# A change to a kernel

A Trainium2 kernel in Tile for eight cores. Each change is traced through the code before it is run; then its result is given, and at the end why.

## The inputs

From the reference program:

~~~python
D_MODEL = 1024
BATCH = 1
SEQ = 512
DEPTH = 1
GRID_W = 64
HEAD_DIM = 64
NA_HEADS = 8
NA_WIN_H = 8
NA_WIN_W = 16
GQA_HEADS = 8
GQA_KV_HEADS = 2
Q_BLOCK = 128
ROPE_THETA = 10000.0
PEER_HEADS = 8
PEER_NKEYS = 128
PEER_EXPERTS = PEER_NKEYS * PEER_NKEYS
PEER_QDIM = 256
PEER_HALF = PEER_QDIM // 2
PEER_TOPK = 16
PEER_CHUNK = 128
EPS = 1e-6
NA_WIDTH = NA_HEADS * HEAD_DIM
GQA_Q_WIDTH = GQA_HEADS * HEAD_DIM
GQA_KV_WIDTH = GQA_KV_HEADS * HEAD_DIM
IN_SPLITS = (NA_WIDTH, NA_WIDTH, NA_WIDTH, GQA_Q_WIDTH, GQA_KV_WIDTH, GQA_KV_WIDTH, D_MODEL, D_MODEL)
IN_WIDTH = sum(IN_SPLITS)
IN_SPLIT_POINTS = tuple(int(p) for p in np.cumsum(IN_SPLITS)[:-1])
kernel_name = "hybrid_natten_gqa_peer_encoder"
_drawn_inputs = setup_float32
def setup_float32(seed: int = 0) -> dict:
    key = jax.random.key(0)
    ks = jax.random.split(key, 16)
    f32 = jnp.float32
    nrm = lambda k, shape, scale: jax.random.normal(k, shape, f32) * scale
    return {
        "x": nrm(ks[0], (BATCH, SEQ, D_MODEL), 1.0),
        "norm1_g": 1.0 + nrm(ks[1], (DEPTH, D_MODEL), 0.1),
        "w_in": nrm(ks[2], (DEPTH, D_MODEL, IN_WIDTH), D_MODEL ** -0.5),
        "na_rpb": nrm(ks[3], (DEPTH, NA_HEADS, 2 * NA_WIN_H - 1, 2 * NA_WIN_W - 1), 0.5),
        "gqa_q_norm_g": 1.0 + nrm(ks[4], (DEPTH, HEAD_DIM), 0.1),
        "gqa_k_norm_g": 1.0 + nrm(ks[5], (DEPTH, HEAD_DIM), 0.1),
        "w_proj_a": nrm(ks[6], (DEPTH, NA_WIDTH, D_MODEL), NA_WIDTH ** -0.5),
        "w_proj_b": nrm(ks[7], (DEPTH, GQA_Q_WIDTH, D_MODEL), GQA_Q_WIDTH ** -0.5),
        "w_out": nrm(ks[8], (DEPTH, D_MODEL, D_MODEL), D_MODEL ** -0.5),
        "norm2_g": 1.0 + nrm(ks[9], (DEPTH, D_MODEL), 0.1),
        "peer_w_q": nrm(ks[10], (DEPTH, D_MODEL, PEER_HEADS * PEER_QDIM), D_MODEL ** -0.5),
        "peer_sub_keys": nrm(ks[11], (DEPTH, PEER_HEADS, 2, PEER_NKEYS, PEER_HALF), PEER_HALF ** -0.5),
        "peer_u": nrm(ks[12], (DEPTH, PEER_EXPERTS, D_MODEL), D_MODEL ** -0.5),
        "peer_v": nrm(ks[13], (DEPTH, PEER_EXPERTS, D_MODEL), PEER_HEADS ** -0.5),
        "norm_f_g": 1.0 + nrm(ks[14], (D_MODEL,), 0.1),
    }
def setup_float32(seed=0):
    import zlib
    import numpy as np
    out = dict(_drawn_inputs(seed))
    spreads = {}
    factors = {'gqa_q_norm_g': 4.656, 'gqa_k_norm_g': 4.395}
    for name, (base, spread) in spreads.items():
        noise = np.random.default_rng([zlib.crc32(name.encode()), seed]).standard_normal(out[name].shape)
        drawn = base * np.exp(spread * noise) if base else spread * noise
        out[name] = jnp.asarray(drawn.astype(out[name].dtype))
    for name, factor in factors.items():
        out[name] = (out[name] * factor).astype(out[name].dtype)
    return out
def setup_inputs():
    return {k: jnp.asarray(v).astype(jnp.bfloat16) for k, v in setup_float32(0).items()}
~~~

## The kernel

This version passes the check below. Parts that the changes do not touch are left out, as marked.

~~~python
import numpy as np
import ml_dtypes
from concourse import mybir
import concourse.bass as bass
from concourse.kernels.custom_comms.mesh import tile_mesh_alltoall_device, tile_mesh_allgather_device
BF = mybir.dt.bfloat16
F32 = mybir.dt.float32
U32 = mybir.dt.uint32
I32 = mybir.dt.int32
SYNC = mybir.DependencyInfo(mybir.DependencyClass.Sync, mybir.DependencyReason.DATA)
ALL = [list(range(8))]
A8 = ("core_a", "core_b", "hbm")
ACT = mybir.ActivationFunctionType
OP = mybir.AluOpType
AX = mybir.AxisListType
NEG = -1e30
EPS = 1e-6
# ... lines 18 to 25 left out
def _tables():
# ... lines 27 to 40 left out
    cb = np.concatenate([np.eye(128, dtype=np.float32), np.ones((128, 128), np.float32), iota, msk], 1)
    return np.ascontiguousarray(rope, dtype=np.float32), cb.astype(bf)
def kernel(tc, ins, outs):
    nc = tc.nc
    V, S, T, P = nc.vector, nc.scalar, nc.tensor, nc.gpsimd
    rope_np, cb_np = _tables()
    rope_d = nc.inline_tensor(rope_np, name="ropetab")
    cb_d = nc.inline_tensor(cb_np, name="cbtab")
    pid = nc.sync.partition_id()
    kvo = (pid // 4) * 64
    with (
# ... lines 52 to 57 stand in the diff
        cur = {"k": 0, "a": 0, "w": 0, "q": 0, "u": 0}
        K0 = 16384
        base = {"k": 0, "t": K0, "u": K0 + 32768, "q": K0 + 65536, "w": K0 + 98304, "a": K0 + 131072}
        def mk(name, shape, dt, reg, at=None):
            n = int(np.prod(shape[1:])) * esz[dt]
            n = (n + 31) // 32 * 32
            if at is None:
                at = cur[reg]
                cur[reg] += n
            MX[reg] = max(MX.get(reg, (0, '')), (at + n, name))
            return sb.tile(shape, dt, name=name, tag=name, offset=base[reg] + at)
        def tp(name):
            return ps.tile([128, 1024], BF, name=name, tag="tp", bufs=2)
        def mm(name):
            return ps.tile([128, 512], F32, name=name, tag="mm", bufs=6)
        def bcast(ap, shape):
            return ap.to_broadcast(shape)
        cb = mk("cb", [128, 448], BF, "k")
        ident, ones, iota, wmask = cb[:, 0:128], cb[:, 128:256], cb[:, 256:384], cb[:, 384:448]
        identf = mk("identf", [128, 128], F32, "k")
        onesf = mk("onesf", [128, 128], F32, "k")
        gro = mk("gro", [24, 128], BF, "k")
        gcol = mk("gcol", [128, 24], F32, "k")
        g1f, g2f, gff = gcol[:, 0:8], gcol[:, 8:16], gcol[:, 16:24]
        iou = mk("iou", [128, 128], U32, "k")
        code = mk("code", [128, 80], U32, "k")
        keys = mk("keys", [128, 2, 128], BF, "k")
# ... lines 85 to 90 stand in the diff
        whi = mk("whi", [128, 8, 640], BF, "a")
        wlo = mk("wlo", [128, 8, 128], BF, "a")
        ropet = mk("ropet", [128, 2, 4, 64], F32, "a")
        gqk = mk("gqk", [128, 2, 64], BF, "a")
        ropeC = mk("ropeC", [128, 4, 2, 64], F32, "a")
# ... lines 96 to 211 stand in the diff
            gsw = gqk[:, j, :].rearrange("p (s h i) -> p s h i", s=2, h=2)
            for h in range(2):
                for s in range(2):
                    P.tensor_tensor(
# ... lines 216 to 313 stand in the diff
        V.tensor_copy(xownT[:].rearrange("p n t -> p (n t)"), t[:, 0:512])
        t = tp("kt")
# ... lines 316 to 375 stand in the diff
        a_c = cur["a"]
        cur["a"] = 24576
        rtt = {}
        for ch in range(2):
            rtt[ch] = dict(
                sc=rt(f"sc{ch}", [128, 4, 128], U32), tmp=rt(f"tmp{ch}", [128, 4, 128], F32),
# ... lines 382 to 385 left out
        for ch in range(2):
            cur["a"] = (40960, a_c)[ch]
            rtt[ch].update(
                v16=rt(f"v16{ch}", [128, 4, 16], F32), i16=rt(f"i16{ch}", [128, 4, 16], U32), if16=rt(f"if16{ch}", [128, 4, 16], BF),
                bs=rt(f"bs{ch}", [128, 2, 16], F32), ab=rt(f"ab{ch}", [128, 2, 2, 16], U32),
                abf=rt(f"abf{ch}", [128, 4, 16], BF), oh=rt(f"oh{ch}", [128, 64, 16], BF), pr=rt(f"pr{ch}", [128, 64, 16], BF),
                ij=rt(f"ij{ch}", [128, 4, 16], BF), gg=rt(f"gg{ch}", [128, 2, 16], BF), dif=rt(f"dif{ch}", [128, 2, 16], F32),
                th=rt(f"th{ch}", [128, 2, 16], F32), dn=rt(f"dn{ch}", [128, 2, 16], F32), z=rt(f"z{ch}", [128, 2], F32),
# ... lines 394 to 406 stand in the diff
            v = d["v16"]
            for g in range(4):
                V.max(v[:, g, 0:8], scf[:, g, :])
                V.match_replace(d["tmp"][:, g, :], v[:, g, 0:8], scf[:, g, :], -3e38)
                V.max(v[:, g, 8:16], d["tmp"][:, g, :])
            V.tensor_scalar(d["i16"][:], v[:].bitcast(U32), 127, None, OP.bitwise_and)
# ... lines 413 to 434 left out
            V.tensor_tensor(d["pr"][:].rearrange("p (g k) a -> p g k a", g=4), d["oh"][:].rearrange("p (g k) a -> p g k a", g=4),
                            d["if16"][:].unsqueeze(2).to_broadcast([128, 4, 16, 16]), OP.mult)
            with nc.allow_low_precision("exact integers below 128"):
                V.tensor_reduce(d["ij"][:].rearrange("p g k -> p (g k)"), d["pr"][:], AX.X, OP.add)
            V.tensor_scalar(d["dn"][:], d["th"][:], -1.0, 1.0, OP.mult, OP.add)
            V.reciprocal(d["dn"][:], d["dn"][:])
            V.scalar_tensor_tensor(d["th"][:], d["th"][:], 1.0, d["dn"][:], OP.add, OP.mult)
# ... lines 442 to 447 stand in the diff
                    src = d["gg"][:, m, :] if q == 2 else d["ij"][:, m * 2 + q, :]
                    T.transpose(t[0:16, (q * 2 + m) * 128:(q * 2 + m + 1) * 128], src, ident)
            V.tensor_copy(d["snd"][:], t[0:16, 0:768].rearrange("p (q s t) -> p s q t", q=3, s=8))
# ... lines 451 to 469 stand in the diff
                pz = mm(f"pact{i}")
# ... lines 471 to 485 stand in the diff
        fin = []
        for c in range(2):
            fin.append(dict(
                x2=mk(f"x2{c}", [128, 8, 32], F32, "a", at=1024 + c * 4096), sq=mk(f"fsq{c}", [128, 8, 32], BF, "a", at=2048 + c * 4096),
                rs=mk(f"frs{c}", [128, 32], F32, "a", at=2560 + c * 4096), ys=mk(f"ys{c}", [128, 256], BF, "a", at=2688 + c * 4096),
                x2g=mk(f"x2g{c}", [128, 8, 32], F32, "a", at=3200 + c * 4096), rv=mk(f"frv{c}", [128, 32], F32, "a", at=4224 + c * 4096),
# ... lines 492 to 504 stand in the diff
                    n = n2 * 2 + nn
                    for i in range(16):
                        T.matmul(po[:, nn * 256:(nn + 1) * 256], lhsT=vt[i // 4][:, i % 4, n * 128:(n + 1) * 128], rhs=h[:, i, :], start=(i == 0), stop=(i == 15))
                (V.tensor_copy if n2 % 2 == 0 else S.copy)(
                    osend[ch][:, :, n2 * 2:n2 * 2 + 2, :], po[:].rearrange("p (n s t) -> p s n t", n=2, s=8))
            tile_mesh_alltoall_device(tc, orv[ch][:], osend[ch][:].rearrange("p s n t -> p s (n t)"), replica_groups=ALL)
        def finish(ch):
# ... lines 512 to 514 left out
            for r in range(8):
                T.matmul(pr[:, 0:256], lhsT=ident, rhs=orv[ch][:, r, :], start=(r == 0), stop=(r == 7))
            V.tensor_tensor(f["x2"][:], pr[:, 0:256].rearrange("p (n t) -> p n t", n=8), x1T[:, :, ts], OP.add)
            S.activation(f["sq"][:], f["x2"][:], ACT.Square)
            V.tensor_tensor(f["x2g"][:], f["x2"][:], gff.unsqueeze(2).to_broadcast([128, 8, 32]), OP.mult)
            p2 = mm(f"pf{ch}")
# ... lines 521 to 527 stand in the diff
                q, nn = n // 2, n % 2
                T.transpose(t[q * 32:(q + 1) * 32, nn * 128:(nn + 1) * 128], yl[ch][:, n, :], ident, tile_position=(0, q * 32))
            V.tensor_copy(f["ys"][:], t[:, 0:256])
            tile_mesh_allgather_device(tc, yr[ch][:], f["ys"][:], "R P F -> S P R F", replica_groups=ALL)
# ... lines 532 to 538 stand in the diff
~~~

## The check

Each version is built for the chip and then run in the instruction-level simulator with its race detector on. The run must end, and the outputs must be finite and agree with the reference within bounds. A version can fail by a data race, a semaphore race, a deadlock, NaN or inf, wrong values, a read of memory that it has not written, or a refusal by the build. The simulator fills memory that was never written with NaN and refuses most reads of bytes that still belong to an earlier tile. Tile gives a tile its slot at its first write; tiles of one tag take their slots in the order in which the code first writes them, while other ready work may be reordered; a deadlock over slots is found when the kernel is built.

## Change 1, to the kernel above

~~~diff
--- before.py
+++ after.py
@@ -52,6 +52,7 @@
         tc.sbuf_pool(name="sb", bufs=1) as sb,
         tc.psum_pool(name="ps", bufs=1) as ps,
         tc.tile_pool(name="dr", bufs=1, space=bass.MemoryType.DRAM) as dr,
+        tc.manual_schedule(),
     ):
         esz = {BF: 2, F32: 4, U32: 4, I32: 4}
         MX = {}
@@ -85,6 +86,7 @@
         KT = mk("KT", [128, 2, 128], BF, "k")
         x1T = mk("x1T", [128, 8, 64], F32, "k")
         xownT = mk("xownT", [128, 8, 64], BF, "k")
+        xown = mk("xown", [64, 1024], BF, "k")
         x = mk("x", [128, 4, 1024], BF, "a")
         xT = mk("xT", [128, 8, 512], BF, "a")
         wr = mk("wr", [128, 8, 640], BF, "a")
@@ -96,116 +98,112 @@
         ropeS = mk("ropeS", [128, 4, 2, 64], F32, "a")
         T2 = mk("T2", [128, 14, 64], BF, "a")
         zrow = mk("zrow", [128, 128], BF, "a")
+        wab = mk("wab", [128, 8, 1024], BF, "w")
+        wout = mk("wout", [128, 8, 1024], BF, "w")
+        un = [mk(f"un{i}", [128, 4, 1024], BF, "u") for i in range(4)]
+        uT = sb.tile([128, 8, 2048], BF, name="uT", tag="uT", offset=base["t"])
+        wq = mk("wq", [128, 8, 256], BF, "q")
+        dum = mk("dum", [128, 8], F32, "k")
+        zd = dr.tile([15, 8192], BF, name="zd")
         xin = ins["x"][0].rearrange("(a p) d -> p a d", p=128)
         w_in = ins["w_in"][0].rearrange("(n p) c -> p n c", p=128)
-        for a in range(2):
-            nc.sync.dma_start(out=x[:, 2 * a:2 * a + 2, :], in_=xin[:, 2 * a:2 * a + 2, :])
-        nc.scalar.dma_start(out=cb[:], in_=cb_d[:, :])
+        u_in = ins["peer_u"][0].rearrange("(i p) d -> p i d", p=128)
+        v_in = ins["peer_v"][0].rearrange("(i p) d -> p i d", p=128)
+        D = nc.sync.dma_start
+        def wload(lo, n, off):
+            D(out=wr[:, :, lo:lo + n], in_=w_in[:, :, bass.ds(off, n)])
+        D(out=x[:, 0, :], in_=xin[:, 0, :])
+        D(out=cb[:], in_=cb_d[:, :])
+        for a in range(1, 4):
+            D(out=x[:, a, :], in_=xin[:, a, :])
         for j, g in enumerate((ins["norm1_g"][0], ins["norm2_g"][0], ins["norm_f_g"])):
-            nc.scalar.dma_start(out=gro[j * 8:j * 8 + 8, :], in_=g.rearrange("(n p) -> n p", p=128))
+            D(out=gro[j * 8:j * 8 + 8, :], in_=g.rearrange("(n p) -> n p", p=128))
         P.memset(zrow[0:15, :], NEG)
-        nc.scalar.dma_start(out=zrow[0:15, 48:79], in_=ins["na_rpb"][0, 0])
-        nc.sync.dma_start(out=wr[:, :, 192:256], in_=w_in[:, :, bass.ds(pid * 64 + 1536, 64)])
-        for j in range(2):
-            nc.sync.dma_start(out=wr[:, :, 256 + 64 * j:320 + 64 * j], in_=w_in[:, :, bass.ds(kvo + 2048 + 128 * j, 64)])
-        for j in (2, 0, 1):
-            nc.sync.dma_start(out=wr[:, :, 64 * j:64 * j + 64], in_=w_in[:, :, bass.ds(pid * 64 + 512 * j, 64)])
-        zd = dr.tile([15, 8192], BF, name="zd")
-        nc.scalar.dma_start(out=zd[:, :].rearrange("x (r s) -> x r s", s=128), in_=zrow[0:15, :].unsqueeze(1).to_broadcast([15, 64, 128]))
-        nc.scalar.dma_start(out=ropet[:], in_=rope_d[:, :, :, :])
-        nc.scalar.dma_start(out=gqk[:, 0, :], in_=ins["gqa_q_norm_g"][0:1, :].to_broadcast([128, 64]))
-        nc.scalar.dma_start(out=gqk[:, 1, :], in_=ins["gqa_k_norm_g"][0:1, :].to_broadcast([128, 64]))
+        D(out=zrow[0:15, 48:79], in_=ins["na_rpb"][0, 0])
+        wload(192, 64, pid * 64 + 1536)
+        wload(256, 64, kvo + 2048)
+        wload(320, 64, kvo + 2176)
+        wload(128, 64, pid * 64 + 1024)
+        D(out=zd[:, :].rearrange("x (r s) -> x r s", s=128), in_=zrow[0:15, :].unsqueeze(1).to_broadcast([15, 64, 128]))
+        D(out=ropet[:], in_=rope_d[:, :, :, :])
+        D(out=gqk[:, 0, :], in_=ins["gqa_q_norm_g"][0:1, :].to_broadcast([128, 64]))
+        D(out=gqk[:, 1, :], in_=ins["gqa_k_norm_g"][0:1, :].to_broadcast([128, 64]))
+        wload(0, 64, pid * 64)
+        wload(64, 64, pid * 64 + 512)
         for rr in range(2):
-            nc.scalar.dma_start(
+            D(
                 out=T2[64 * rr:64 * rr + 64, :, :],
                 in_=zd[1 - rr:15 - rr, 63:8191].rearrange("x (c s) -> c x s", s=127)[:, :, 0:64],
             )
-        for j in range(2):
-            wlast = nc.sync.dma_start(out=wr[:, :, 384 + 128 * j:512 + 128 * j], in_=w_in[:, :, bass.ds(pid * 128 + 2304 + 1024 * j, 128)])
-        xown = mk("xown", [64, 1024], BF, "k")
-        wab = mk("wab", [128, 8, 1024], BF, "w")
-        wout = mk("wout", [128, 8, 1024], BF, "w")
-        u_in = ins["peer_u"][0].rearrange("(i p) d -> p i d", p=128)
-        v_in = ins["peer_v"][0].rearrange("(i p) d -> p i d", p=128)
-        un = [mk(f"un{i}", [128, 4, 1024], BF, "u") for i in range(4)]
-        wq = mk("wq", [128, 8, 256], BF, "q")
-        def late_loads(after):
-            first = nc.sync.dma_start(out=xown[:], in_=ins["x"][0, bass.ds(pid * 64, 64), :])
-            tc.add_manual_dep(first.ins, after.ins.name, SYNC, reason="load order")
-            nc.sync.dma_start(out=wab[0:64], in_=ins["w_proj_a"][0].rearrange("(r p) d -> p r d", p=64))
-            nc.sync.dma_start(out=wab[64:128], in_=ins["w_proj_b"][0].rearrange("(r p) d -> p r d", p=64))
-            nc.sync.dma_start(out=wout[:], in_=ins["w_out"][0].rearrange("(n p) d -> p n d", p=128))
-            nc.sync.dma_start(out=keys[:], in_=ins["peer_sub_keys"][0, 0].rearrange("p n c -> n p c"))
-            nc.sync.dma_start(out=wq[:], in_=ins["peer_w_q"][0].rearrange("(n p) c -> p n c", p=128))
-            for i in range(4):
-                nc.sync.dma_start(out=un[i][:], in_=u_in[:, 4 * i:4 * i + 4, :])
+        wload(384, 128, pid * 128 + 2304)
+        wload(512, 128, pid * 128 + 3328)
+        D(out=un[0][:], in_=u_in[:, 0:4, :])
+        D(out=wab[0:64], in_=ins["w_proj_a"][0].rearrange("(r p) d -> p r d", p=64))
+        D(out=wab[64:128], in_=ins["w_proj_b"][0].rearrange("(r p) d -> p r d", p=64))
+        D(out=xown[:], in_=ins["x"][0, bass.ds(pid * 64, 64), :])
+        D(out=keys[:], in_=ins["peer_sub_keys"][0, 0].rearrange("p n c -> n p c"))
+        D(out=wq[:], in_=ins["peer_w_q"][0].rearrange("(n p) c -> p n c", p=128))
+        V.memset(dum[:], 0.0)
+        V.memset(onesf[:], 1.0)
+        S.activation(dum[:], dum[:], ACT.Exp)
         P.iota(iou[:], [[1, 128]], base=0, channel_multiplier=0)
         P.iota(code[:, 0:64], [[16, 8], [1, 8]], base=0, channel_multiplier=0)
         P.iota(code[:, 64:72], [[1, 8]], base=8, channel_multiplier=0)
         P.iota(code[:, 72:80], [[16, 8]], base=128, channel_multiplier=0)
-        V.memset(onesf[:], 1.0)
         V.tensor_copy(identf[:], ident)
-        def rsqrt(y, v, tmp):
+        def rsqrt_steps(y, v, tmp):
             yi, ti = y.bitcast(I32), tmp.bitcast(U32)
-            V.tensor_scalar(ti, v.bitcast(U32), 1, None, OP.logical_shift_right)
-            V.tensor_scalar(yi, tmp.bitcast(I32), -1.0, float(0x5F3759DF), OP.mult, OP.add)
+            out = [
+                lambda: V.tensor_scalar(ti, v.bitcast(U32), 1, None, OP.logical_shift_right),
+                lambda: V.tensor_scalar(yi, tmp.bitcast(I32), -1.0, float(0x5F3759DF), OP.mult, OP.add),
+            ]
             for _ in range(3):
-                V.tensor_tensor(tmp, y, y, OP.mult)
-                V.scalar_tensor_tensor(tmp, tmp, -0.5, v, OP.mult, OP.mult)
-                V.scalar_tensor_tensor(y, tmp, 1.5, y, OP.add, OP.mult)
-        Ta = base["a"]
+                out += [
+                    lambda: V.tensor_tensor(tmp, y, y, OP.mult),
+                    lambda: V.scalar_tensor_tensor(tmp, tmp, -0.5, v, OP.mult, OP.mult),
+                    lambda: V.scalar_tensor_tensor(y, tmp, 1.5, y, OP.add, OP.mult),
+                ]
+            return out
+        def weave(main, fill):
+            fill = list(fill)
+            for m in main:
+                m()
+                if fill:
+                    fill.pop(0)()
+            for f in fill:
+                f()
         ssq = mk("ssq", [128, 4], F32, "k")
         sqj = mk("sqj", [128, 1024], BF, "a", at=26624)
-        for a in range(4):
-            S.activation(sqj[:], x[:, a, :], ACT.Square, accum_out=ssq[:, a:a + 1])
         rstd = mk("rstd", [128, 4], F32, "k")
         vv = mk("vv", [128, 8], F32, "k")
         vt_ = mk("vt_", [128, 8], F32, "k")
-        V.tensor_scalar(vv[:, 0:4], ssq[:], 1.0 / 1024, EPS, OP.mult, OP.add)
-        rsqrt(rstd[:], vv[:, 0:4], vt_[:, 0:4])
+        for a in range(4):
+            t = tp(f"xt{a}")
+            for n in range(8):
+                T.transpose(t[:, n * 128:(n + 1) * 128], x[:, a, n * 128:(n + 1) * 128], ident)
+            V.tensor_copy(xT[:, :, a * 128:(a + 1) * 128], t[:].rearrange("p (n t) -> p n t", n=8))
+            S.activation(sqj[:], x[:, a, :], ACT.Square, accum_out=ssq[:, a:a + 1])
         gtp = tp("gtp")
         T.transpose(gtp[:, 0:24], gro[:], ident[0:24, 0:24])
         V.tensor_copy(gcol[:], gtp[:, 0:24])
-        for a in range(4):
-            t = tp(f"xt{a}")
-            for n in range(8):
-                T.transpose(t[:, n * 128:(n + 1) * 128], x[:, a, n * 128:(n + 1) * 128], ident)
-            (V.tensor_copy if a % 2 == 0 else S.copy)(xT[:, :, a * 128:(a + 1) * 128], t[:].rearrange("p (n t) -> p n t", n=8))
-        for n in range(8):
-            V.tensor_scalar(whi[:, n, 192:384], wr[:, n, 192:384], g1f[:, n:n + 1], None, OP.mult)
-            V.scalar_tensor_tensor(wlo[:, n, :], wr[:, n, 192:320], g1f[:, n:n + 1], whi[:, n, 192:320], OP.mult, OP.subtract)
-        for n in range(8):
-            V.tensor_scalar(whi[:, n, 0:192], wr[:, n, 0:192], g1f[:, n:n + 1], None, OP.mult)
-        for n in range(8):
-            wscale = V.tensor_scalar(whi[:, n, 384:640], wr[:, n, 384:640], g1f[:, n:n + 1], None, OP.mult)
-        late_loads(wscale)
+        def wsc(lo, hi, n):
+            return lambda: V.tensor_scalar(whi[:, n, lo:hi], wr[:, n, lo:hi], g1f[:, n:n + 1], None, OP.mult)
         dgo = cur["a"]
         dg = mk("dg", [128, 4, 128], F32, "a")
         Rb = mk("Rb", [128, 512], F32, "a")
-        rbp = mm("rbp")
+        def wl(n):
+            return lambda: V.scalar_tensor_tensor(wlo[:, n, :], wr[:, n, 192:320], g1f[:, n:n + 1], whi[:, n, 192:320], OP.mult, OP.subtract)
+        def dgs(a):
+            return lambda: V.tensor_scalar(dg[:, a, :], identf[:], rstd[:, a:a + 1], None, OP.mult)
+        pre = [lambda: V.tensor_scalar(vv[:, 0:4], ssq[:], 1.0 / 1024, EPS, OP.mult, OP.add)]
+        pre += rsqrt_steps(rstd[:], vv[:, 0:4], vt_[:, 0:4])
+        weave([f for n in range(8) for f in (wsc(192, 320, n), wl(n))], pre)
         for a in range(4):
-            V.tensor_scalar(dg[:, a, :], identf[:], rstd[:, a:a + 1], None, OP.mult)
-            T.matmul(rbp[:, a * 128:(a + 1) * 128], lhsT=onesf[:], rhs=dg[:, a, :], start=True, stop=True)
-        S.copy(Rb[:], rbp[:])
-        Vt = mk("Vt", [128, 4, 128], BF, "a")
-        qk32 = mk("qk32", [128, 4, 2, 64], F32, "a")
-        for a in range(4):
-            pp = mm(f"nat{a}")
-            for n in range(8):
-                T.matmul(pp[:, 0:128].rearrange("p (a b) -> p a b", b=64), lhsT=xT[:, n, a * 128:(a + 1) * 128], rhs=whi[:, n, 128:512].rearrange("p (a b) -> p a b", b=192)[:, :, 0:64], start=(n == 0), stop=(n == 7))
-            for n in range(8):
-                T.matmul(pp[:, 128:256], lhsT=xT[:, n, a * 128:(a + 1) * 128], rhs=whi[:, n, 192:320], start=(n == 0), stop=False)
-                T.matmul(pp[:, 128:256], lhsT=xT[:, n, a * 128:(a + 1) * 128], rhs=wlo[:, n, :], start=False, stop=(n == 7))
-            S.activation(Vt[:, a, :], pp[:, 0:128], ACT.Copy, scale=rstd[:, a:a + 1])
-            V.tensor_copy(qk32[:, a], pp[:, 128:256].rearrange("p (a d) -> p a d", a=2))
-        qaT = mk("qaT", [64, 512], BF, "a")
-        kaT = mk("kaT", [64, 512], BF, "a")
-        send1 = mk("send1", [128, 8, 192], BF, "a")
-        pq = mm("pqk")
+            dgs(a)()
         for n in range(8):
-            T.matmul(pq[:], lhsT=whi[:, n, 0:128], rhs=xT[:, n, :], start=(n == 0), stop=(n == 7))
-        V.scalar_tensor_tensor(qaT[:], pq[0:64, :], 0.125, Rb[0:64, :], OP.mult, OP.mult)
-        V.tensor_tensor(kaT[:], pq[64:128, :], Rb[64:128, :], OP.mult)
+            V.tensor_scalar(whi[:, n, 320:384], wr[:, n, 320:384], g1f[:, n:n + 1], None, OP.mult)
+        for n in range(8):
+            V.tensor_scalar(whi[:, n, 128:192], wr[:, n, 128:192], g1f[:, n:n + 1], None, OP.mult)
         CS = [128, 4, 64]
         for j in range(2):
             P.tensor_tensor(ropeC[:, :, j, :], ropet[:, 0], gqk[:, j, :].unsqueeze(1).to_broadcast(CS), OP.mult)
@@ -216,98 +214,180 @@
                         ropeS[:, :, j, s * 32 + h * 16:s * 32 + h * 16 + 16],
                         ropet[:, 1, :, s * 32 + h * 16:s * 32 + h * 16 + 16],
                         gsw[:, s, 1 - h, :].unsqueeze(1).to_broadcast([128, 4, 16]), OP.mult)
-        AO = 0
-        sq32 = mk("sq32", [128, 8, 64], F32, "a", at=AO)
-        qn = mk("qn", [128, 8, 64], F32, "a", at=AO + 2048)
-        t1 = mk("t1", [128, 8, 64], F32, "a", at=AO + 4096)
-        t2 = mk("t2", [128, 8, 64], F32, "a", at=AO + 6144)
+        P.tensor_tensor(T2[:], T2[:], wmask.unsqueeze(1).to_broadcast([128, 14, 64]), OP.add)
+        T2f = T2[:].rearrange("p x w -> p (x w)")
+        Vt = mk("Vt", [128, 4, 128], BF, "a")
+        nat = mm("nat")
+        for a in range(4):
+            ns = slice(a * 128, (a + 1) * 128)
+            for n in range(8):
+                T.matmul(nat[:, ns], lhsT=xT[:, n, ns], rhs=whi[:, n, 192:320], start=(n == 0), stop=False)
+                T.matmul(nat[:, ns], lhsT=xT[:, n, ns], rhs=wlo[:, n, :], start=False, stop=(n == 7))
+        rbp = mm("rbp")
+        for a in range(4):
+            T.matmul(rbp[:, a * 128:(a + 1) * 128], lhsT=onesf[:], rhs=dg[:, a, :], start=True, stop=True)
+        S.copy(Rb[:], rbp[:])
+        vps = mm("vps")
+        for a in range(4):
+            ns = slice(a * 128, (a + 1) * 128)
+            for n in range(8):
+                T.matmul(vps[:, ns].rearrange("p (a b) -> p a b", b=64), lhsT=xT[:, n, ns], rhs=whi[:, n, 128:512].rearrange("p (a b) -> p a b", b=192)[:, :, 0:64], start=(n == 0), stop=(n == 7))
+        for a in range(4):
+            S.activation(Vt[:, a, :], vps[:, a * 128:(a + 1) * 128], ACT.Copy, scale=rstd[:, a:a + 1])
+        qaT = mk("qaT", [64, 512], BF, "a")
+        kaT = mk("kaT", [64, 512], BF, "a")
+        qk32 = mk("qk32", [128, 4, 2, 64], F32, "a")
+        send1 = mk("send1", [128, 8, 192], BF, "a")
+        sq32 = mk("sq32", [128, 8, 64], F32, "a", at=0)
+        qn = mk("qn", [128, 8, 64], F32, "a", at=2048)
+        t1 = mk("t1", [128, 8, 64], F32, "a", at=4096)
+        t2 = mk("t2", [128, 8, 64], F32, "a", at=6144)
         ms = mk("ms", [128, 4, 2], F32, "k")
         r2 = mk("r2", [128, 4], F32, "k")
+        msf = ms[:].rearrange("p a j -> p (a j)")
         qkv = qk32[:].rearrange("p a j d -> p (a j) d")
-        V.tensor_tensor(sq32[:], qkv, qkv, OP.mult)
-        V.tensor_reduce(ms[:].rearrange("p a j -> p (a j)"), sq32[:], AX.X, OP.add)
-        V.scalar_tensor_tensor(r2[:], rstd[:], 1.0 / 64, rstd[:], OP.mult, OP.mult)
-        V.tensor_tensor(ms[:], ms[:], r2[:].unsqueeze(2).to_broadcast([128, 4, 2]), OP.mult)
-        V.tensor_scalar(vv[:], ms[:].rearrange("p a j -> p (a j)"), EPS, None, OP.add)
-        rsqrt(ms[:].rearrange("p a j -> p (a j)"), vv[:], vt_[:])
-        V.tensor_tensor(ms[:], ms[:], rstd[:].unsqueeze(2).to_broadcast([128, 4, 2]), OP.mult)
-        V.tensor_tensor(qn[:], qkv, ms[:].rearrange("p a j -> p (a j)").unsqueeze(2).to_broadcast([128, 8, 64]), OP.mult)
-        V.tensor_tensor(t1[:], qn[:], ropeC[:].rearrange("p a j d -> p (a j) d"), OP.mult)
-        qv = qn[:].rearrange("p b (s h i) -> p (b s) h i", s=2, h=2)
+        natv = nat[:].rearrange("p (b d) -> p b d", d=64)
+        pq = mm("pqk")
+        for n in range(8):
+            T.matmul(pq[:], lhsT=whi[:, n, 0:128], rhs=xT[:, n, :], start=(n == 0), stop=(n == 7))
+        S.copy(qk32[:].rearrange("p a j d -> p (a j d)"), nat[:])
+        qv = qk32[:].rearrange("p a j (s h i) -> p (a j s) h i", s=2, h=2)
         sv = ropeS[:].rearrange("p a j (s h i) -> p (a j s) h i", s=2, h=2)
         tv = t2[:].rearrange("p b (s h i) -> p (b s) h i", s=2, h=2)
-        for h in range(2):
-            P.tensor_tensor(tv[:, :, h, :], qv[:, :, 1 - h, :], sv[:, :, h, :], OP.mult)
-        V.tensor_tensor(t1[:], t1[:], t2[:], OP.add)
-        r32 = t1[:].rearrange("p (a j) d -> p a j d", j=2)
+        P.tensor_tensor(tv[:, :, 0, :], qv[:, :, 1, :], sv[:, :, 0, :], OP.mult)
+        V.tensor_scalar(whi[:, 0, 0:128], wr[:, 0, 0:128], g1f[:, 0:1], None, OP.mult)
+        for n in range(1, 8):
+            V.tensor_scalar(whi[:, n, 0:128], wr[:, n, 0:128], g1f[:, n:n + 1], None, OP.mult)
+        V.scalar_tensor_tensor(r2[:], rstd[:], 1.0 / 64, rstd[:], OP.mult, OP.mult)
+        V.tensor_tensor(sq32[:], qkv, qkv, OP.mult)
+        V.tensor_reduce(msf, sq32[:], AX.X, OP.add)
+        chain = [
+            lambda: V.tensor_tensor(ms[:], ms[:], r2[:].unsqueeze(2).to_broadcast([128, 4, 2]), OP.mult),
+            lambda: V.tensor_scalar(vv[:], msf, EPS, None, OP.add),
+        ] + rsqrt_steps(msf, vv[:], vt_[:]) + [
+            lambda: V.tensor_tensor(ms[:], ms[:], rstd[:].unsqueeze(2).to_broadcast([128, 4, 2]), OP.mult),
+        ]
+        fill = [
+            lambda: V.tensor_tensor(t1[:], qkv, ropeC[:].rearrange("p a j d -> p (a j) d"), OP.mult),
+            lambda: V.tensor_tensor(tv[:, :, 1, :], qv[:, :, 0, :], sv[:, :, 1, :], OP.mult),
+            lambda: V.tensor_tensor(t1[:], t1[:], t2[:], OP.add),
+            lambda: V.scalar_tensor_tensor(qaT[:], pq[0:64, :], 0.125, Rb[0:64, :], OP.mult, OP.mult),
+            lambda: V.tensor_tensor(kaT[:], pq[64:128, :], Rb[64:128, :], OP.mult),
+        ]
+        weave(chain, fill)
+        V.tensor_tensor(qn[:], t1[:], msf.unsqueeze(2).to_broadcast([128, 8, 64]), OP.mult)
+        r32 = qn[:].rearrange("p (a j) d -> p a j d", j=2)
         X1 = mk("X1", [128, 4, 2, 64], BF, "a")
         X2 = mk("X2", [128, 4, 2, 64], BF, "a")
         X3 = mk("X3", [128, 4, 64], BF, "a")
         V.tensor_copy(X1[:, :, 0, :], r32[:, :, 0, :])
         V.tensor_copy(X2[:, :, 0, :], r32[:, :, 1, :])
-        S.copy(X2[:, :, 1, :], r32[:, :, 1, :])
         V.tensor_tensor(X1[:, :, 1, :], r32[:, :, 0, :], X1[:, :, 0, :], OP.subtract)
         V.tensor_tensor(X3[:], r32[:, :, 1, :], X2[:, :, 0, :], OP.subtract)
         X1T = mk("X1T", [128, 512], BF, "a")
         X2T = mk("X2T", [128, 512], BF, "a")
         X3T = mk("X3T", [64, 512], BF, "a")
+        Pm = [mk(f"Pm{i}", [128, 4, 512], BF, "a", at=16384 + i * 4096) for i in range(2)]
+        PT = [mk(f"PT{i}", [128, 4, 4, 128], BF, "a", at=8192 + i * 4096) for i in range(2)]
+        nmx = mk("nmx", [128, 2, 4], F32, "k")
+        nms = mk("nms", [128, 2, 4], F32, "k")
+        sm = mk("sm", [128, 4, 2], F32, "k")
+        yn = mk("yn", [128, 4, 128], BF, "a", at=26624)
+        spt = {}
+        def score(at, j):
+            sp = spt[at, j] = mm(f"s{at}{j}")
+            js = slice(j * 128, (j + 1) * 128)
+            if at == 0:
+                T.matmul(sp[:], lhsT=qaT[:, js], rhs=kaT[:], start=True, stop=False)
+                T.matmul(sp[:], lhsT=ident, rhs=T2f[:, (6 - 2 * j) * 64:(14 - 2 * j) * 64], start=False, stop=True)
+            else:
+                T.matmul(sp[:], lhsT=X1T[:, js], rhs=X2T[:], start=True, stop=False)
+                T.matmul(sp[:], lhsT=X1T[0:64, js], rhs=X3T[:], start=False, stop=True)
+        def smx(at, j):
+            sp = spt[at, j]
+            sc = 1.0 if at == 0 else 0.125
+            V.tensor_reduce(nmx[:, at, j:j + 1], sp[:], AX.X, OP.max)
+            V.tensor_scalar(nms[:, at, j:j + 1], nmx[:, at, j:j + 1], -sc, None, OP.mult)
+            S.activation(Pm[at][:, j, :], sp[:], ACT.Exp, bias=nms[:, at, j:j + 1], scale=sc, accum_out=sm[:, j, at:at + 1])
+        def ptr(at, jj):
+            t = tp(f"pt{at}{jj}")
+            for j in range(2):
+                for k in range(4):
+                    T.transpose(t[:, (j * 4 + k) * 128:(j * 4 + k + 1) * 128], Pm[at][:, 2 * jj + j, k * 128:(k + 1) * 128], ident)
+            (V.tensor_copy if jj == 0 else S.copy)(PT[at][:, 2 * jj:2 * jj + 2].rearrange("p j k q -> p (j k q)"), t[:])
+        def av(at, py):
+            for j in range(4):
+                for k in range(4):
+                    T.matmul(py[:, j * 64:j * 64 + 64], lhsT=PT[at][:, j, k, :], rhs=Vt[:, k, at * 64:at * 64 + 64], start=(k == 0), stop=(k == 3))
+        def norm_y(at, py):
+            V.reciprocal(sm[:, :, at], sm[:, :, at])
+            V.tensor_tensor(yn[:, :, at * 64:at * 64 + 64], py[:, 0:256].rearrange("p (j d) -> p j d", d=64),
+                            sm[:, :, at:at + 1].to_broadcast([128, 4, 64]), OP.mult)
+        uev = [0]
+        def u_tile(i, eng):
+            t = tp(f"ut{i}")
+            for n in range(8):
+                T.transpose(t[:, n * 128:(n + 1) * 128], un[i // 4][:, i % 4, n * 128:(n + 1) * 128], ident)
+            (S.copy if eng else V.tensor_copy)(uT[:, :, i * 128:(i + 1) * 128], t[:].rearrange("p (n e) -> p n e", n=8))
+        gt = [mk(f"gt{gi}", [128, 512], F32, "a", at=(24576, dgo)[gi]) for gi in range(2)]
+        def gate(gi):
+            pg = mm(f"pg{gi}")
+            for n in range(8):
+                T.matmul(pg[:], lhsT=whi[:, n, 384 + gi * 128:512 + gi * 128], rhs=xT[:, n, :], start=(n == 0), stop=(n == 7))
+            V.tensor_tensor(gt[gi][:], pg[:], Rb[:], OP.mult)
+            S.activation(send1[:, :, 64 + gi * 64:128 + gi * 64], gt[gi][:].rearrange("p (s t) -> p s t", s=8), ACT.Tanh, scale=0.5)
+        for n in range(8):
+            S.activation(whi[:, n, 384:640], wr[:, n, 384:640], ACT.Copy, scale=g1f[:, n:n + 1])
+        score(0, 0)
+        score(0, 1)
+        smx(0, 0)
+        S.copy(X2[:, :, 1, :], r32[:, :, 1, :])
         tx = tp("tx")
         ty = tp("ty")
         for a in range(4):
             T.transpose(tx[:, a * 128:(a + 1) * 128], X1[:, a].rearrange("p j d -> p (j d)"), ident)
             T.transpose(tx[:, 512 + a * 128:512 + (a + 1) * 128], X2[:, a].rearrange("p j d -> p (j d)"), ident)
             T.transpose(ty[0:64, a * 128:(a + 1) * 128], X3[:, a], ident)
+        smx(0, 1)
         V.tensor_copy(X1T[:], tx[:, 0:512])
         S.copy(X2T[:], tx[:, 512:1024])
         V.tensor_copy(X3T[:], ty[0:64, 0:512])
-        V.tensor_tensor(T2[:], T2[:], wmask.unsqueeze(1).to_broadcast([128, 14, 64]), OP.add)
-        T2f = T2[:].rearrange("p x w -> p (x w)")
-        for gi in range(2):
-            pg = mm(f"pg{gi}")
-            for n in range(8):
-                T.matmul(pg[:], lhsT=whi[:, n, 384 + gi * 128:512 + gi * 128], rhs=xT[:, n, :], start=(n == 0), stop=(n == 7))
-            gt = mk(f"gt{gi}", [128, 512], F32, "a", at=(24576, dgo)[gi])
-            V.tensor_tensor(gt[:], pg[:], Rb[:], OP.mult)
-            S.activation(send1[:, :, 64 + gi * 64:128 + gi * 64], gt[:].rearrange("p (s t) -> p s t", s=8), ACT.Tanh, scale=0.5)
-        Pm = [mk(f"Pm{i}", [128, 4, 512], BF, "a", at=16384 + i * 4096) for i in range(2)]
-        PT = [mk(f"PT{i}", [128, 4, 4, 128], BF, "a", at=8192 + i * 4096) for i in range(2)]
-        nmx = mk("nmx", [128, 2, 4], F32, "k")
-        nms = mk("nms", [128, 2, 4], F32, "k")
-        sm = mk("sm", [128, 4, 2], F32, "k")
-        py = mm("py")
-        for at in range(2):
-            for j in range(4):
-                sp = mm(f"s{at}{j}")
-                js = slice(j * 128, (j + 1) * 128)
-                if at == 0:
-                    T.matmul(sp[:], lhsT=qaT[:, js], rhs=kaT[:], start=True, stop=False)
-                    T.matmul(sp[:], lhsT=ident, rhs=T2f[:, (6 - 2 * j) * 64:(14 - 2 * j) * 64], start=False, stop=True)
-                else:
-                    T.matmul(sp[:], lhsT=X1T[:, js], rhs=X2T[:], start=True, stop=False)
-                    T.matmul(sp[:], lhsT=X1T[0:64, js], rhs=X3T[:], start=False, stop=True)
-                sc = 1.0 if at == 0 else 0.125
-                V.tensor_reduce(nmx[:, at, j:j + 1], sp[:], AX.X, OP.max)
-                V.tensor_scalar(nms[:, at, j:j + 1], nmx[:, at, j:j + 1], -sc, None, OP.mult)
-                S.activation(Pm[at][:, j, :], sp[:], ACT.Exp, bias=nms[:, at, j:j + 1], scale=sc, accum_out=sm[:, j, at:at + 1])
-            for jj in range(2):
-                t = tp(f"pt{at}{jj}")
-                for j in range(2):
-                    for k in range(4):
-                        T.transpose(t[:, (j * 4 + k) * 128:(j * 4 + k + 1) * 128], Pm[at][:, 2 * jj + j, k * 128:(k + 1) * 128], ident)
-                (V.tensor_copy if jj == 0 else S.copy)(PT[at][:, 2 * jj:2 * jj + 2].rearrange("p j k q -> p (j k q)"), t[:])
-            for j in range(4):
-                for k in range(4):
-                    T.matmul(py[:, j * 128 + at * 64:j * 128 + at * 64 + 64], lhsT=PT[at][:, j, k, :], rhs=Vt[:, k, at * 64:at * 64 + 64], start=(k == 0), stop=(k == 3))
-        V.reciprocal(sm[:], sm[:])
-        yn = mk("yn", [128, 4, 128], BF, "a", at=26624)
-        V.tensor_tensor(yn[:].rearrange("p j (a d) -> p (j a) d", a=2), py[:].rearrange("p (b d) -> p b d", d=64),
-                        sm[:].rearrange("p j a -> p (j a)").unsqueeze(2).to_broadcast([128, 8, 64]), OP.mult)
+        score(0, 2)
+        score(0, 3)
+        smx(0, 2)
+        smx(0, 3)
+        score(1, 0)
+        score(1, 1)
+        smx(1, 0)
+        ptr(0, 0)
+        smx(1, 1)
+        score(1, 2)
+        score(1, 3)
+        smx(1, 2)
+        gate(0)
+        smx(1, 3)
+        gate(1)
+        ptr(0, 1)
+        S.activation(dum[:], dum[:], ACT.Gelu)
+        ptr(1, 0)
+        py0 = mm("py0")
+        av(0, py0)
+        norm_y(0, py0)
+        ptr(1, 1)
+        py1 = mm("py1")
+        av(1, py1)
+        norm_y(1, py1)
         t = tp("yt")
         for j in range(4):
             T.transpose(t[:, j * 128:(j + 1) * 128], yn[:, j, :], ident)
-        V.tensor_copy(send1[:, :, 0:64], t[:, 0:512].rearrange("p (s t) -> p s t", s=8))
+        sent = V.tensor_copy(send1[:, :, 0:64], t[:, 0:512].rearrange("p (s t) -> p s t", s=8))
         recv1 = mk("recv1", [128, 8, 192], BF, "a", at=4096)
         tile_mesh_alltoall_device(tc, recv1[:], send1[:], replica_groups=ALL)
+        wo_in = ins["w_out"][0].rearrange("(n p) d -> p n d", p=128)
+        l1 = D(out=wout[:, :, 0:512], in_=wo_in[:, :, 0:512])
+        tc.add_manual_dep(l1.ins, sent.ins.name, SYNC, reason="load order")
+        D(out=wout[:, :, 512:1024], in_=wo_in[:, :, 512:1024])
+        D(out=un[1][:], in_=u_in[:, 4:8, :])
         t = tp("xo")
         for n in range(8):
             T.transpose(t[:, n * 64:(n + 1) * 64], xown[:, n * 128:(n + 1) * 128], ident[0:64, 0:64])
@@ -316,60 +396,64 @@
         for k in range(2):
             T.transpose(t[:, k * 128:(k + 1) * 128], keys[:, k, :], ident)
         S.copy(KT[:].rearrange("p k n -> p (k n)"), t[:, 0:256])
-        uT = sb.tile([128, 8, 2048], BF, name="uT", tag="uT", offset=base["t"])
-        def u_tile(i):
-            t = tp(f"ut{i}")
-            for n in range(8):
-                T.transpose(t[:, n * 128:(n + 1) * 128], un[i // 4][:, i % 4, n * 128:(n + 1) * 128], ident)
-            S.copy(uT[:, :, i * 128:(i + 1) * 128], t[:].rearrange("p (n e) -> p n e", n=8))
+        for i in range(4):
+            u_tile(i, i % 2)
         cur["a"] = 40960
-        m1 = mk("m1", [128, 512], F32, "a")
-        m2 = mk("m2", [128, 512], F32, "a")
+        m1 = mk("m1", [128, 2, 256], F32, "a")
+        m2 = mk("m2", [128, 2, 256], F32, "a")
         mT = mk("mT", [128, 8, 64], BF, "a")
-        pa, pb = mm("pa"), mm("pb")
-        for n in range(8):
-            for r in range(8):
-                for pz, lo in ((pa, 0), (pb, 64)):
-                    T.matmul(pz[:, n * 64:(n + 1) * 64], lhsT=wab[lo:lo + 64, r, n * 128:(n + 1) * 128], rhs=recv1[lo:lo + 64, r, 0:64], start=(r == 0), stop=(r == 7))
-        V.scalar_tensor_tensor(m1[:].rearrange("p (r t) -> p r t", r=8), recv1[:, :, 64:128], 1.0, pa[:].rearrange("p (r t) -> p r t", r=8), OP.add, OP.mult)
-        V.scalar_tensor_tensor(m2[:].rearrange("p (r t) -> p r t", r=8), recv1[:, :, 128:192], 1.0, pb[:].rearrange("p (r t) -> p r t", r=8), OP.add, OP.mult)
-        V.tensor_tensor(mT[:].rearrange("p r t -> p (r t)"), m1[:], m2[:], OP.add)
-        px = mm("px")
-        for n in range(8):
-            for k in range(8):
-                T.matmul(px[:, n * 64:(n + 1) * 64], lhsT=wout[:, k, n * 128:(n + 1) * 128], rhs=mT[:, k, :], start=(k == 0), stop=(k == 7))
-        x1f = x1T[:].rearrange("p n t -> p (n t)")
-        V.scalar_tensor_tensor(x1f, px[:], 0.5, xownT[:].rearrange("p n t -> p (n t)"), OP.mult, OP.add)
+        for h in range(2):
+            pa, pb = mm(f"pa{h}"), mm(f"pb{h}")
+            hs = slice(4 * h, 4 * h + 4)
+            for n in range(4):
+                for r in range(8):
+                    for pz, lo in ((pa, 0), (pb, 64)):
+                        T.matmul(pz[:, n * 64:(n + 1) * 64], lhsT=wab[lo:lo + 64, r, (4 * h + n) * 128:(4 * h + n + 1) * 128], rhs=recv1[lo:lo + 64, r, 0:64], start=(r == 0), stop=(r == 7))
+            V.scalar_tensor_tensor(m1[:, h].rearrange("p (r t) -> p r t", r=4), recv1[:, hs, 64:128], 1.0, pa[:, 0:256].rearrange("p (r t) -> p r t", r=4), OP.add, OP.mult)
+            V.scalar_tensor_tensor(m2[:, h].rearrange("p (r t) -> p r t", r=4), recv1[:, hs, 128:192], 1.0, pb[:, 0:256].rearrange("p (r t) -> p r t", r=4), OP.add, OP.mult)
+            V.tensor_tensor(mT[:, hs].rearrange("p r t -> p (r t)"), m1[:, h], m2[:, h], OP.add)
+        u_tile(4, 1)
         sqb = mk("sqb", [128, 8, 64], BF, "a")
-        S.activation(sqb[:].rearrange("p n t -> p (n t)"), x1f, ACT.Square)
         x1g = mk("x1g", [128, 8, 64], F32, "a")
-        V.tensor_tensor(x1g[:], x1T[:], g2f.unsqueeze(2).to_broadcast([128, 8, 64]), OP.mult)
         pss = mm("pss")
+        for h in range(2):
+            hs = slice(4 * h, 4 * h + 4)
+            px = mm(f"px{h}")
+            for n in range(4):
+                for k in range(8):
+                    T.matmul(px[:, n * 64:(n + 1) * 64], lhsT=wout[:, k, (4 * h + n) * 128:(4 * h + n + 1) * 128], rhs=mT[:, k, :], start=(k == 0), stop=(k == 7))
+            V.scalar_tensor_tensor(x1T[:, hs], px[:, 0:256].rearrange("p (n t) -> p n t", n=4), 0.5, xownT[:, hs], OP.mult, OP.add)
+            S.activation(sqb[:, hs], x1T[:, hs], ACT.Square)
+            V.tensor_tensor(x1g[:, hs], x1T[:, hs], g2f[:, hs].unsqueeze(2).to_broadcast([128, 4, 64]), OP.mult)
         for n in range(8):
             T.matmul(pss[:, 0:64], lhsT=ones, rhs=sqb[:, n, :], start=(n == 0), stop=(n == 7))
         rs2 = mk("rs2", [128, 64], F32, "a")
         rv = mk("rv", [128, 64], F32, "a")
         rt_ = mk("rt_", [128, 64], F32, "a")
         V.tensor_scalar(rv[:], pss[:, 0:64], 1.0 / 1024, EPS, OP.mult, OP.add)
-        rsqrt(rs2[:], rv[:], rt_[:])
+        for f in rsqrt_steps(rs2[:], rv[:], rt_[:]):
+            f()
         x1nT = mk("x1nT", [128, 8, 64], BF, "a")
-        V.tensor_tensor(x1nT[:], x1g[:], rs2[:].unsqueeze(1).to_broadcast([128, 8, 64]), OP.mult)
+        normed = V.tensor_tensor(x1nT[:], x1g[:], rs2[:].unsqueeze(1).to_broadcast([128, 8, 64]), OP.mult)
         xg = mk("xg", [128, 8, 8, 64], BF, "a", at=0)
         tile_mesh_allgather_device(tc, xg[:].rearrange("p r n t -> p r (n t)"), x1nT[:].rearrange("p n t -> p (n t)"), "R P F -> S P R F", replica_groups=ALL)
-        for i in range(16):
-            u_tile(i)
-        qT = mk("qT", [128, 2, 2, 8, 32], BF, "a")
-        for p in range(2):
-            pqq = mm(f"pq{p}")
-            for n in range(8):
-                T.matmul(pqq[:].rearrange("p (r t) -> p r t", r=8), lhsT=wq[:, n, p * 128:(p + 1) * 128], rhs=xg[:, :, n, :], start=(n == 0), stop=(n == 7))
-            (V.tensor_copy if p == 0 else S.copy)(qT[:, p], pqq[:].rearrange("p (r c t) -> p c r t", r=8, c=2))
-        act = mk("act", [128, 16, 512], BF, "a", at=8192)
+        l2 = D(out=un[2][:], in_=u_in[:, 8:12, :])
+        tc.add_manual_dep(l2.ins, normed.ins.name, SYNC, reason="load order")
+        D(out=un[3][:], in_=u_in[:, 12:16, :])
+        for i in range(5, 8):
+            u_tile(i, i % 2)
         iotaF = mk("iotaF", [128, 128, 32], BF, "w", at=0)
         Aoh = mk("Aoh", [128, 128, 32], BF, "w", at=8192)
         Boh = mk("Boh", [128, 128, 32], BF, "w", at=16384)
         hid1 = mk("hid1", [128, 16, 256], BF, "w", at=24576)
         P.tensor_copy(iotaF[:], iota.unsqueeze(2).to_broadcast([128, 128, 32]))
+        qT = mk("qT", [128, 2, 2, 8, 32], BF, "a")
+        for p in range(2):
+            pqq = mm(f"pq{p}")
+            for n in range(8):
+                T.matmul(pqq[:].rearrange("p (r t) -> p r t", r=8), lhsT=wq[:, n, p * 128:(p + 1) * 128], rhs=xg[:, :, n, :], start=(n == 0), stop=(n == 7))
+            (V.tensor_copy if p == 1 else S.copy)(qT[:, p], pqq[:].rearrange("p (r c t) -> p c r t", r=8, c=2))
+        act = mk("act", [128, 16, 512], BF, "a", at=8192)
         def rt(name, shape, dt):
             return mk(name, shape, dt, "a")
         a_lim = 40960
@@ -394,13 +478,16 @@
                 snd=rt(f"snd{ch}", [16, 8, 3, 32], BF), idx=rt(f"idx{ch}", [128, 3, 32], BF),
             )
         osend = [mk(f"osend{ch}", [128, 8, 8, 32], BF, "q", at=ch * 8192) for ch in range(2)]
-        def routing(ch):
-            d = rtt[ch]
-            psc = mm(f"psc{ch}")
+        pscs = {}
+        def key_scores(ch):
+            psc = pscs[ch] = mm(f"psc{ch}")
             for m in range(2):
                 for p in range(2):
                     g = m * 2 + p
                     T.matmul(psc[:, g * 128:(g + 1) * 128], lhsT=qT[:, p, ch, m * 4:m * 4 + 4, :].rearrange("p r t -> p (r t)"), rhs=KT[:, p, :], start=True, stop=True)
+        def routing(ch):
+            d = rtt[ch]
+            psc = pscs[ch]
             V.scalar_tensor_tensor(d["sc"][:], psc[:].bitcast(U32).rearrange("p (g n) -> p g n", g=4), 0xFFFFFF80,
                                    iou[:].unsqueeze(1).to_broadcast([128, 4, 128]), OP.bitwise_and, OP.bitwise_or)
             scf = d["sc"][:].bitcast(F32)
@@ -442,6 +529,8 @@
             V.tensor_reduce(d["z"][:], d["th"][:], AX.X, OP.add)
             V.reciprocal(d["z"][:], d["z"][:])
             V.tensor_tensor(d["gg"][:], d["th"][:], d["z"][:].unsqueeze(2).to_broadcast([128, 2, 16]), OP.mult)
+        def send_idx(ch):
+            d = rtt[ch]
             t = tp(f"ix{ch}")
             for q in range(3):
                 for m in range(2):
@@ -451,19 +540,20 @@
             tile_mesh_alltoall_device(tc, d["idx"][:].rearrange("p q t -> p (q t)"), d["snd"][:].rearrange("p s q t -> p s (q t)"), "R k S f -> S (R k) f", replica_groups=ALL)
         gs = [mk(f"gsend{c}", [128, 8, 16, 32], BF, "q", at=c * 8192) for c in range(2)]
         gr = [mk(f"grecv{c}", [128, 8, 16, 32], BF, "q", at=16384 + c * 8192) for c in range(2)]
-        def build(ch):
+        def onehots(ch):
             d = rtt[ch]
             sh = [128, 128, 32]
             V.tensor_tensor(Aoh[:], iotaF[:], d["idx"][:, 0, :].unsqueeze(1).to_broadcast(sh), OP.is_equal)
             V.tensor_tensor(Boh[:], iotaF[:], d["idx"][:, 1, :].unsqueeze(1).to_broadcast(sh), OP.is_equal)
             V.tensor_tensor(Boh[:], Boh[:], d["idx"][:, 2, :].unsqueeze(1).to_broadcast(sh), OP.mult)
-            for b in range(8):
-                pg = mm(f"pG{ch}{b}")
-                for k in range(4):
-                    tt = b * 4 + k
-                    T.matmul(pg[:, k * 128:(k + 1) * 128], lhsT=Boh[:, :, tt], rhs=Aoh[:, :, tt], start=True, stop=True)
-                (V.tensor_copy if b % 4 == 3 else S.copy)(
-                    gs[ch][:].rearrange("p s i t -> p (s i) t")[:, :, b * 4:(b + 1) * 4], pg[:].rearrange("p (t i) -> p i t", t=4))
+        def build_mm(ch, b):
+            pg = mm(f"pG{ch}{b}")
+            for k in range(4):
+                tt = b * 4 + k
+                T.matmul(pg[:, k * 128:(k + 1) * 128], lhsT=Boh[:, :, tt], rhs=Aoh[:, :, tt], start=True, stop=True)
+            (V.tensor_copy if b % 4 == 3 else S.copy)(
+                gs[ch][:].rearrange("p s i t -> p (s i) t")[:, :, b * 4:(b + 1) * 4], pg[:].rearrange("p (t i) -> p i t", t=4))
+        def send_g(ch):
             tile_mesh_alltoall_device(tc, gr[ch][:].rearrange("p r i t -> p r (i t)"), gs[ch][:].rearrange("p s i t -> p s (i t)"), replica_groups=ALL)
         def act_tiles(lo, hi):
             for i in range(lo, hi):
@@ -471,15 +561,6 @@
                 for n in range(8):
                     T.matmul(pz[:].rearrange("p (r t) -> p r t", r=8), lhsT=uT[:, n, i * 128:(i + 1) * 128], rhs=xg[:, :, n, :], start=(n == 0), stop=(n == 7))
                 S.activation(act[:, i, :], pz[:], ACT.Gelu)
-        routing(0)
-        act_tiles(0, 16)
-        cur["u"] = 0
-        vt = [mk(f"vt{i}", [128, 4, 1024], BF, "u") for i in range(4)]
-        for i in range(4):
-            nc.sync.dma_start(out=vt[i][:], in_=v_in[:, 4 * i:4 * i + 4, :])
-        build(0)
-        routing(1)
-        build(1)
         hid = [mk("hid0", [128, 16, 256], BF, "a", at=24576), hid1]
         orv = [mk(f"orv{c}", [128, 8, 256], BF, "a", at=24576 + 8192 + c * 4096) for c in range(2)]
         yl = [mk(f"yl{c}", [128, 8, 32], BF, "a", at=c * 512) for c in range(2)]
@@ -492,13 +573,15 @@
                 rt=mk(f"frt{c}", [128, 32], F32, "a", at=4352 + c * 4096),
             ))
         yr = [mk(f"yr{c}", [128, 8, 256], BF, "a", at=8192 + 2048 + c * 4096) for c in range(2)]
-        def experts(ch):
+        def gate_act(ch):
             h = hid[ch]
             for q in range(4):
                 V.tensor_tensor(
                     h[:, q * 4:q * 4 + 4, :].rearrange("p i (r t) -> p i r t", r=8),
                     act[:, q * 4:q * 4 + 4, :].rearrange("p i (r t) -> p i r t", r=8)[:, :, :, ch * 32:(ch + 1) * 32],
                     gr[ch][:, :, q * 4:q * 4 + 4, :].rearrange("p r i t -> p i r t"), OP.mult)
+        def experts(ch):
+            h = hid[ch]
             for n2 in range(4):
                 po = mm(f"po{ch}{n2}")
                 for nn in range(2):
@@ -521,7 +604,8 @@
             for n in range(8):
                 T.matmul(p2[:, 0:32], lhsT=ones, rhs=f["sq"][:, n, :], start=(n == 0), stop=(n == 7))
             V.tensor_scalar(f["rv"][:], p2[:, 0:32], 1.0 / 1024, EPS, OP.mult, OP.add)
-            rsqrt(f["rs"][:], f["rv"][:], f["rt"][:])
+            for g in rsqrt_steps(f["rs"][:], f["rv"][:], f["rt"][:]):
+                g()
             V.tensor_tensor(yl[ch][:], f["x2g"][:], f["rs"][:].unsqueeze(1).to_broadcast([128, 8, 32]), OP.mult)
             t = tp(f"yt{ch}")
             for n in range(8):
@@ -532,7 +616,39 @@
             ov = outs[0][0].rearrange("(r c t) (q f) -> c q t r f", c=2, t=32, q=4)
             for q in range(4):
                 nc.sync.dma_start(out=ov[ch, q], in_=yr[ch][q * 32:(q + 1) * 32])
+        key_scores(0)
+        key_scores(1)
+        act_tiles(0, 4)
+        routing(0)
+        act_tiles(4, 6)
+        send_idx(0)
+        for i in range(8, 12):
+            u_tile(i, 1)
+            act_tiles(i - 2, i - 1)
+        routing(1)
+        act_tiles(10, 12)
+        send_idx(1)
+        for i in range(12, 14):
+            u_tile(i, 1)
+        act_tiles(12, 14)
+        onehots(0)
+        for b in range(8):
+            build_mm(0, b)
+        send_g(0)
+        for i in range(14, 16):
+            u_tile(i, 1)
+        act_tiles(14, 16)
+        cur["u"] = 0
+        vt = [mk(f"vt{i}", [128, 4, 1024], BF, "u") for i in range(4)]
+        for i in range(4):
+            D(out=vt[i][:], in_=v_in[:, 4 * i:4 * i + 4, :])
+        onehots(1)
+        for b in range(8):
+            build_mm(1, b)
+        send_g(1)
+        gate_act(0)
         experts(0)
+        gate_act(1)
         experts(1)
         finish(0)
         finish(1)
~~~

### Trace

1. Hunks in order.
   - Context: adds `tc.manual_schedule()`, and `xown`, in region "k", is made earlier in the code.
   - Loads: all go through `D = nc.sync.dma_start`; `wab`, `wout`, `un`, `uT`, `wq`, `dum` and `zd` are made early.
   - Front end: `rsqrt_steps`/`weave`; `whi` scaling split into column ranges; PSUM tiles `nat`, `rbp`, `vps`, `pqk` (tag "mm", 6 slots).
   - Attention: `score`, `smx`, `ptr`, `av`, `norm_y`, `gate` interleaved; `py` split in two.
   - Projection: halves `pa{h}`, `pb{h}`, `px{h}`.
   - Routing and experts: `key_scores`, `send_idx`, `onehots`, `build_mm`, `send_g`, `gate_act`, and a new call order at the end.

2. Loads. `wload` fills `wr` columns 192:256, 256:320, 320:384, 128:192, 0:64, 64:128, 384:512, 512:640. That is all 640 columns, each before its scaling in the code. `un[0]` is loaded early, `un[1]` after `sent`, `un[2]` and `un[3]` after `normed`. `u_tile(0..3)` uses `un[0]`, 4..7 uses `un[1]`, 8..11 `un[2]`, 12..15 `un[3]`; each load precedes its read. `dum` is set by `V.memset` before `ACT.Exp`. These close.

3. `rsqrt_steps` closes over `y`, `v`, `tmp`, `yi`, `ti`, none of which the loop rebinds, so late binding does no harm. `wsc(lo, hi, n)` and `wl(n)` bind by argument. The main list of the first `weave` has 16 entries and `pre` has 1 + 2 + 9 = 12. All run, in order, and `dgs(a)` follows with `rstd` finished. In the second, `chain` has 2 + 11 + 1 = 14 entries and `fill` has 5. `t1` is written by fill 1 and added to `t2` by fill 3, after fill 2 wrote the other half of `t2`. These close.

4. Which columns of `whi` are written, and when? In code order:
   - `weave([f for n in range(8) for f in (wsc(192, 320, n), wl(n))], pre)`: columns 192:320.
   - `V.tensor_scalar(whi[:, n, 320:384], ...)`, then `whi[:, n, 128:192]`.
   - Much later, `V.tensor_scalar(whi[:, 0, 0:128], wr[:, 0, 0:128], ...)` and `for n in range(1, 8): V.tensor_scalar(whi[:, n, 0:128], ...)`.
   - Later still, `S.activation(whi[:, n, 384:640], ...)`.

5. Who reads them? `nat` reads 192:320 and is served. `vps` reads `whi[:, n, 128:512]` rearranged with b=192 and cut to 0:64, i.e. 128:192 and 320:384, both served. `gate` reads 384:640 after the ScalarE loop in the code. `pq` reads 0:128 with `T.matmul(pq[:], lhsT=whi[:, n, 0:128], rhs=xT[:, n, :], start=(n == 0), stop=(n == 7))`.

6. Where does that `pq` loop stand? Right after `pq = mm("pqk")`, before `S.copy(qk32[:]...)`, before the GpSimd product into `tv[:, :, 0, :]`, and hence before both lines that write `whi[:, n, 0:128]`. Could an earlier line fill these columns under another name? The removed block held `V.tensor_scalar(whi[:, n, 0:192], wr[:, n, 0:192], ...)`, which covered them before `pq`; nothing before `pq` in the new code does. Dependencies follow the traced order, so the later VectorE writes become write-after-read successors of the matmul. They wait for it, instead of the matmul waiting for them. No reordering can put the write first.

7. What do those bytes hold? Region "a" offsets: `x` takes 4·1024·2 = 8192, `xT` 8·512·2 = 8192, `wr` 8·640·2 = 10240, so `whi` begins at 26624. `sqj` sits at 26624 with 2048 bytes. Row n of `whi` is 1280 bytes.
   - First trip, n=0: bytes 26624 to 26880, left by the `sqj` squares, another tile's data.
   - n=1: 27904 to 28160, still inside `sqj`, which ends at 28672.
   - Middle trip, n=4: 31744 to 32000; no printed earlier write touches them, so they hold the NaN fill.
   - Last, n=7: 35584 to 35840, likewise never written.

   So the first trip already reads stale bytes of another tile, and n=2 onward reads unwritten memory. If it ran on, NaN would reach `qaT` and `kaT`, then the scores. The read itself is the first fault.

8. Does anything break earlier in the build? PT0 lies at 8192 to 12288, over `xT` rows n=0..3, and `ptr(0, 0)` comes before `gate(0)` and `gate(1)`, which still read `xT`. Could that wait close a cycle? The VectorE copy into PT0 must wait for the last `xT` reader, the `gate(1)` matmuls. On TensorE those come after `score(1, 2)`, `score(1, 3)` and `gate(0)`. The "mm" slots needed are s11 (held), s12, s13, pg0 and pg1, five of six, with s00..s03 and s10 already released by their exponentials before the stalled copy. The "tp" tile is not needed by the gates. With per-engine order the wait resolves. If the manual mode fixed one global order it would be a build-time deadlock; the printed lines do not settle that, so it stays possible only.

9. The late order: `psc1` stays in its "mm" slot from `key_scores(1)` until `routing(1)`. After psc0, psc1, pact0..pact3 the six slots are used; pact4 can take psc0's slot. If slots rotated strictly, pact5 would need psc1's slot while the VectorE copy in `send_idx(0)` waits for TensorE transposes queued behind pact5: a cycle. With allocation from a free pool, pact5 takes the slot of an evacuated pact tile. That reading closes it, with the same reservation.

10. Remaining overlays. Pm0 and Pm1 at 16384 to 24576 and `gt0` at 24576 lie over `wr`, whose last read is the 384:640 loop, placed before. `yn` at 26624 lies over `whi`, last read in `gate(1)`, before `norm_y`. `iotaF` and `hid1` lie over `wab` and `wout` after their last matmuls. `vt` follows `u_tile(15)`. GpSimd touches only SBUF (`ropet`, `T2`, `qk32`, `iotaF` among others), never PSUM, as the Trainium skill's PSUM page demands. No further fault.

11. Ranking. The read of `whi[:, n, 0:128]` before its writers is certain on every schedule. The slot cycles of steps 8 and 9 depend on whether the manual mode fixes one global order and on whether slots rotate strictly, and are only possible. The forecast is a refused read of bytes never written, or still another tile's, at the `pqk` matmul; NaN in the scores would be its consequence.

Verdict before the run: it reads memory that it has not written, or goes out of bounds (chance of passing: 4 in 100).

### Result

The version read memory that it had not written, or went out of bounds.

~~~text
concourse.bass_interp.WorkerFailure: Worker process crashed during simulation: 1 (exit code 1), 2 (exit code 1), 3 (exit code 1), 4 (exit code 1), 5 (exit code 1), 6 (exit code 1), 7 (exit code 1), 8 (exit code 1)
Worker 1 raised RuntimeError: Attempt to read data for sbuf tensor whi_121 (id: 21) accessed memory that's potentially conflicting with
- sqj_178 (line 69, id: 39)
(The other workers' errors are in this exception's `raised`, and on stderr.)
~~~

## Trying a fix

Steps 6 and 7 found this. `whi_121` is read while bytes still belong to `sqj_178`: both begin at 26624, and the `pqk` matmul reads `whi[:, 0, 0:128]` before its traced writer. The repair traces all eight 0:128 scalings before that loop.

~~~diff
--- before.py
+++ after.py
@@ -248,4 +248,6 @@
         qkv = qk32[:].rearrange("p a j d -> p (a j) d")
         natv = nat[:].rearrange("p (b d) -> p b d", d=64)
+        for n in range(8):
+            V.tensor_scalar(whi[:, n, 0:128], wr[:, n, 0:128], g1f[:, n:n + 1], None, OP.mult)
         pq = mm("pqk")
         for n in range(8):
@@ -256,7 +258,4 @@
         tv = t2[:].rearrange("p b (s h i) -> p (b s) h i", s=2, h=2)
         P.tensor_tensor(tv[:, :, 0, :], qv[:, :, 1, :], sv[:, :, 0, :], OP.mult)
-        V.tensor_scalar(whi[:, 0, 0:128], wr[:, 0, 0:128], g1f[:, 0:1], None, OP.mult)
-        for n in range(1, 8):
-            V.tensor_scalar(whi[:, n, 0:128], wr[:, n, 0:128], g1f[:, n:n + 1], None, OP.mult)
         V.scalar_tensor_tensor(r2[:], rstd[:], 1.0 / 64, rstd[:], OP.mult, OP.mult)
         V.tensor_tensor(sq32[:], qkv, qkv, OP.mult)
~~~

All eight scalings now precede the `pqk` matmuls, so every row of columns 0:128 is written before it is read. No VectorE instruction stood between the old and new places, so that engine's order stays the same, and no tile or space is added. The build already got past the slot waits of steps 8 and 9. The main risk is the PT0 write over `xT` before the gates, which the first fault may have hidden. Chance of passing: 84 in 100.

The patched version passed the check.

The run confirms that with all eight scalings traced ahead of `pq = mm("pqk")` the check passes; the patched version was not run on a chip. The patch cures the fault: the matmul now waits for its operand instead of its writers waiting for the matmul. The order of the VectorE instructions stays as it was, and no part of the change is given up. The risk named in the forecast, the PT0 write over `xT`, did not show in the run.

## Why change 1 failed

The deciding rule comes from the stated check: most reads of bytes that still belong to an earlier tile, or that were never written, are refused. Dependencies follow the traced order, so a writer placed after its reader protects nothing.

Before the change, `V.tensor_scalar(whi[:, n, 0:192], wr[:, n, 0:192], ...)` stood ahead of the `pqk` loop and filled these columns. A chip would be harmed: by the code the matmul would multiply by foreign bytes, spoiling `qaT` and `kaT`.

The trace in hindsight. Step 6 decided it, and step 7's arithmetic holds. The message confirms the pair of tiles that step 7 named for the first trip.

The doubts of steps 8 and 9 rested on guesses: in step 8 whether the manual mode fixes one global order, in step 9 how slots are given out. The failing version already reached simulation, and a deadlock over slots is found at build. The patched version keeps those lines and ran to the end, so both doubts are settled for this code. Step 7's NaN, had the run continued, stays not run.

To carry over. When one scaling write over a column range is split and its pieces moved, list every reader's columns against the pieces already written at that point in the code, and check which older tile shares those bytes.
